# A change to a kernel

A Trainium2 kernel in raw Bass. Each change is traced through the code before it is run; then its result is given, and at the end why.

## The inputs

From the reference program:

~~~python
D_MODEL = 1024
BATCH = 1
SEQ = 128
DEPTH = 2
DEC_BATCH = 1
DEC_SEQ = 512
PAST_LEN = 128
GRID_W = 64
EPS = 1e-6
ROPE_BASE = 10000.0
Q_BLOCK = 128
N_BRANCH = 4
BRANCH_W = D_MODEL // 4
NA_HEADS = 4
NA_HEAD_DIM = 64
NA_KH = 8
NA_KW = 16
MLA_HEADS = 4
MLA_NOPE = 64
MLA_ROPE = 32
MLA_V = 64
MLA_Q_RANK = 384
MLA_KV_RANK = 256
DF_HEADS = 4
DF_HD = 32
DF_V = 64
SSM_HEADS = 4
SSM_P = 64
SSM_GROUPS = 2
SSM_N = 64
SSM_CONV = 3
SSM_CHUNK = 128
SSM_CONV_DIM = SSM_HEADS * SSM_P + 2 * SSM_GROUPS * SSM_N
N_EXPERTS = 16
EXPERT_FF = 1024
CAP_FACTOR = 2
IN_WIDTHS = (NA_HEADS * NA_HEAD_DIM, NA_HEADS * NA_HEAD_DIM, NA_HEADS * NA_HEAD_DIM,
             MLA_Q_RANK, MLA_KV_RANK, MLA_ROPE,
             DF_HEADS * 2 * DF_HD, DF_HEADS * 2 * DF_HD, DF_HEADS * DF_V,
             SSM_HEADS * SSM_P, SSM_HEADS * SSM_P, SSM_GROUPS * SSM_N, SSM_GROUPS * SSM_N, 2 * SSM_HEADS,
             N_BRANCH * D_MODEL)
IN_WIDTH = sum(IN_WIDTHS)
~~~

The reference program's inputs, by name, type and shape:

~~~text
x_prompt: float32 [1, 128, 1024]
x_sample: float32 [1, 512, 1024]
cache_na_k: float32 [1, 2, 128, 4, 64]
cache_na_v: float32 [1, 2, 128, 4, 64]
cache_mla_ckv: float32 [1, 2, 128, 256]
cache_mla_krope: float32 [1, 2, 128, 32]
cache_df_k: float32 [1, 2, 128, 4, 2, 32]
cache_df_v: float32 [1, 2, 128, 4, 64]
state_ssm: float32 [1, 2, 2, 4, 64, 64]
c: float32 [1, 1024]
c_ctx: float32 [1024]
mod_w: float32 [2, 1024, 6144]
mod_b: float32 [2, 6144]
norm1_g: float32 [2, 1024]
norm2_g: float32 [2, 1024]
w_in: float32 [2, 1024, 7080]
na_rel_bias: float32 [2, 4, 15, 31]
mla_q_norm_g: float32 [2, 384]
mla_kv_norm_g: float32 [2, 256]
mla_w_uq: float32 [2, 384, 384]
mla_w_ukv: float32 [2, 256, 512]
df_lambda: float32 [2, 4, 32]
df_subln_g: float32 [2, 64]
ssm_conv_w: float32 [2, 3, 512]
ssm_conv_b: float32 [2, 512]
ssm_dt_bias: float32 [2, 2, 4]
ssm_a_log: float32 [2, 2, 4]
ssm_d: float32 [2, 4]
ssm_norm_g: float32 [2, 256]
w_branch: float32 [2, 4, 256, 1024]
w_out: float32 [2, 1024, 1024]
router_w: float32 [2, 1024, 16]
exp_w_gate: float32 [2, 16, 1024, 1024]
exp_w_up: float32 [2, 16, 1024, 1024]
exp_w_down: float32 [2, 16, 1024, 1024]
final_norm_g: float32 [1024]
~~~

## The kernel

This version passes the check below. Parts that the changes do not touch are left out, as marked.

~~~python
import math
from contextlib import ExitStack, contextmanager
import numpy as np
import concourse.bass as bass
from concourse import mybir
F32 = mybir.dt.float32
F32R = mybir.dt.float32r
ALU = mybir.AluOpType
ACT = mybir.ActivationFunctionType
AXX = mybir.AxisListType.X
P = 128
D = 1024
KD = D // P
SAMPLE, PROMPT, CTX = 512, 128, 128
T = SAMPLE + PROMPT
NT = T // P
KEYS = SAMPLE + CTX + PROMPT
OWN_P = SAMPLE + CTX
DEPTH = 2
# ... lines 20 to 26 left out
SLOTS = CAP_S + CAP_P
# ... lines 28 to 35 left out
class Count:
    def __init__(self, sem):
        self.sem, self.n = sem, 0
# ... lines 39 to 42 left out
    def link(self, eng, ins):
        self.mark(ins)
        eng.wait_ge(self.sem, self.n)
class Load:
    def __init__(self, sem):
        self.sem, self.n = sem, 0
# ... lines 49 to 55 left out
def stage(nc):
    with ExitStack() as own:
        sems = []
        def sem(name):
            s = own.enter_context(nc.semaphore(name))
            sems.append(s.num)
            return s
        def sb(name, shape, dt=F32):
            return own.enter_context(nc.sbuf_tensor(name, shape, dt))
        block = ExitStack()
        b = block.enter_context(nc.Block())
# ... lines 67 to 69 left out
def layer_row(ap, layer):
    names = " ".join(f"d{i}" for i in range(len(ap.shape) - 1))
    first, rest = ("d0", names.split(" ", 1)[1] if " " in names else "")
    return ap[bass.ds(layer, 1)].rearrange(f"l {names} -> (l {first}) {rest}".strip())
def chunk_columns(vec):
    return vec.rearrange("(c p) -> p c", p=P)
# ... lines 76 to 91 left out
SX_S, SX_P = 1, SAMPLE + 3
def pcol(t):
    return t * P if t < NT - 1 else SAMPLE + 2
def build(nc, io):
    with ExitStack() as whole:
        def sb(name, shape, dt=F32):
            return whole.enter_context(nc.sbuf_tensor(name, shape, dt))
        g = {}
        g["ps"] = whole.enter_context(nc.psum_tensor("ps", [P, 8, 512], F32))
        g["cst"] = sb("cst", [P, C_END])
        g["x"] = sb("x", [P, KD, T])
        g["h"] = sb("h", [P, KD, T])
        g["vec"] = sb("vec", [P, V_END])
        g["cond"] = sb("cond", [P, KD, 2])
        g["mod"] = sb("mod", [P, 48, 2])
        g["gs1"] = sb("gs1", [P, KD, 2])
        g["gs2"] = sb("gs2", [P, KD, 2])
# ... lines 109 to 116 stand in the diff
        with nc.Fori(0, DEPTH) as layer:
            modulation(nc, io, g, layer)
            with ExitStack() as heads, ExitStack() as branches:
                in_weights = ExitStack()
                tensor(in_weights, "in_raw", IN_RAW, side="right")
                norm(nc, g, "n1", g["gs1"], g["mod"][:, 0:8, :], lambda sp: [load_in(sp, io, g, layer, i) for i in range(IN_RAW[1])])
                tensor(heads, "sx", [P, 4, SXW])
                tensor(heads, "sz", [P, 2, T])
                tensor(heads, "dtr", [P, NT, 8])
                with ExitStack() as attn:
                    tensor(attn, "kt", [P, K_N, KEYS])
                    tensor(attn, "qt", [P, 4, T])
                    tensor(attn, "v", [P, 6, 512])
                    tensor(attn, "cq", [P, 3, T])
                    projections(nc, io, g, layer)
                    in_weights.close()
                    tensor(branches, "br", [P, 4, 2, T], side="right")
                    for name, shape in (("qn", [P, 2, T]), ("qr", [P, T]), ("kn", [P, 2, KEYS]), ("mv", [P, 6, 256]),
                                        ("bias", [P, HEADS, 16, GRID_W])):
                        tensor(attn, name, shape)
                    latent_heads(nc, io, g, layer)
                    attention(nc, io, g, layer)
                tensor(branches, "merge_raw", MERGE_RAW, side="right")
                ssm(nc, io, g, layer)
                heads.close()
                merge(nc, io, g, layer)
            norm(nc, g, "n2", g["gs2"], g["mod"][:, 24:32, :])
            with ExitStack() as moe:
                tensor(moe, "expert_raw", EXPERT_RAW)
                tensor(moe, "rows", [SLOTS, NE], mybir.dt.uint32)
                tensor(moe, "weight", [SLOTS, NE])
                with ExitStack() as route:
                    for name, shape in (("htok", [P, NT, D]), ("pos", [P, NT, NE]), ("aff", [P, NT, NE])):
                        tensor(route, name, shape)
# ... lines 151 to 160 stand in the diff
    c, n = in_unit(i)
    sp.dma_start(g["in_raw"][:, i % 2, :, 0:n], layer_row(io["w_mix"], layer).rearrange("(k p) n -> p k n", p=P)[:, :, c:c + n]).then_inc(
        g["in_raw_loaded"][i % 2], 16)
GATE_UNITS, OUT_UNITS = 4 * KD // 2, KD // 2
def merge_loads(i):
    return 32 if i < GATE_UNITS else 16
def load_merge(sp, io, g, layer, i):
    raw, loaded, W = g["merge_raw"][:, i % 2], g["merge_raw_loaded"][i % 2], MERGE_RAW[3]
    if i < GATE_UNITS:
        w_gate = layer_row(io["w_in"], layer)[:, O_GATE:IN_W].rearrange("(k p) n -> p k n", p=P)
        n, c = divmod(i * W, D)
        sp.dma_start(raw[:, 0:KD], w_gate[:, :, i * W:(i + 1) * W]).then_inc(loaded, 16)
        w_branch = layer_row(io["w_branch"], layer).rearrange("n (k p) d -> n p k d", p=P)
        sp.dma_start(raw[:, KD:KD + 2], w_branch[n][:, :, c:c + W]).then_inc(loaded, 16)
    else:
        c = (i - GATE_UNITS) * W
        sp.dma_start(raw[:, 0:KD], layer_row(io["w_out"], layer).rearrange("(k p) n -> p k n", p=P)[:, :, c:c + W]).then_inc(loaded, 16)
EXPERT_UNITS = 6
def load_expert(sp, io, g, layer, e, matrix, half, slot):
    src = io[("exp_w_gate", "exp_w_up", "exp_w_down")[matrix]][bass.ds(layer, 1)]
    src = src[:, e:e + 1] if isinstance(e, int) else src[:, bass.ds(e, 1)]
    columns = slice(half * 512, (half + 1) * 512)
    sp.dma_start(g["expert_raw"][:, slot], src.rearrange("l e (k p) n -> p (l e k) n", p=P)[:, :, columns]).then_inc(
# ... lines 184 to 189 stand in the diff
            start_loads.start(sp, g["cst"][:], io["cst"])
# ... lines 191 to 202 stand in the diff
        th2 = sb("mod_tanh_gated", [P, KD, 2])
        sc = sb("mod_sc", [P, KD, 2])
# ... lines 205 to 228 stand in the diff
                    act.activation(whi[:, i % SPLIT], raw[:, n % RAW, KH * (i % 2):KH * (i % 2 + 1)], ACT.Copy).then_inc(w_hi_ready, 1)
        @block.tensor
        def _(pe):
            pe.wait_ge(silu.sem, 4)
            def columns(n):
                pe.wait_ge(rows_done, n + 1)
                for j in range(4 * n, 4 * n + 4):
                    last = pe.matmul(ps[:, 7, 2 * j:2 * j + 2], rows[:, j * P:(j + 1) * P], cst[0:4, C_PAIR:C_PAIR + 2],
                                     start=True, stop=True)
                last.then_inc(cols_done, 1)
            for n in range(NCH):
                if n >= 4:
                    pe.wait_ge(rows_done, n - 3)
                for i in (2 * n, 2 * n + 1):
                    pe.wait_ge(w_lo_ready, i + 1)
                    for kk in range(KH):
                        k = KH * (i % 2) + kk
# ... lines 246 to 250 left out
            columns(NCH - 1)
        @block.vector
        def _(v):
            v.wait_ge(tanh_done, 1)
            silu.link(v, v.scalar_tensor_tensor(out=th2[:], in0=th[:], scalar=1.0, in1=g["cond"][:], op0=ALU.add, op1=ALU.mult))
            silu.link(v, v.tensor_scalar(sc[:], th2[:], 0.5, None, ALU.mult))
            silu.link(v, v.tensor_copy(scs[:, :, 0:2], sc[:]))
            silu.link(v, v.tensor_tensor(scs[:, :, 2:4], sc[:], scs[:, :, 0:2].bitcast(F32), ALU.subtract))
# ... lines 259 to 261 left out
            for n in range(NCH):
                for i in (2 * n, 2 * n + 1):
                    v.wait_ge(w_hi_ready, i + 1)
                    v.tensor_tensor(wlo[:, i % SPLIT], raw[:, n % RAW, KH * (i % 2):KH * (i % 2 + 1)],
                                    whi[:, i % SPLIT].bitcast(F32), ALU.subtract).then_inc(w_lo_ready, 1)
                if n >= 1:
                    copy_rows(n - 1)
            copy_rows(NCH - 1)
            v.wait_ge(cols_done, NCH)
            v.wait_ge(vec_loaded, 16)
            silu.link(v, v.tensor_tensor(mod[:], ps[:, 7, 0:96].rearrange("p (a b) -> p a b", b=2),
                                         vec[:, V_MODB:V_MODB + 48].unsqueeze(2).broadcast_to([P, 48, 2]), ALU.add))
            for gs, first, gain in ((g["gs1"], 8, V_N1), (g["gs2"], 32, V_N2)):
                silu.mark(v.scalar_tensor_tensor(
                    out=gs[:], in0=mod[:, first:first + 8, :], scalar=1.0,
                    in1=vec[:, gain:gain + 8].unsqueeze(2).broadcast_to([P, KD, 2]), op0=ALU.add, op1=ALU.mult))
def norm(nc, g, name, gain, shift, fetch=None, store=None):
    ps, x, h, cst = g["ps"], g["x"], g["h"], g["cst"]
    with stage(nc) as (block, sem, sb):
# ... lines 281 to 289 left out
        def _(sp):
            if fetch:
                fetch(sp)
            if store is not None:
                for k in range(KD):
                    sp.wait_ge(h_ready, k + 1)
                    sp.dma_start(store[:, k], h[:, k]).then_inc(stored, 16)
                sp.wait_ge(stored, 16 * KD)
        @block.scalar
        def _(act):
# ... lines 300 to 305 left out
            if shift is not None:
                for k in range(KD):
                    act.wait_ge(xn_ready, k + 1)
                    act.activation(h[:, k, 0:SAMPLE], xn[:, k % 4, 0:SAMPLE], ACT.Identity,
                                   bias=shift[:, k, 0:1], scale=gain[:, k, 0:1]).then_inc(h_ready, 1)
# ... lines 311 to 340 left out
def projections(nc, io, g, layer):
    ps, h = g["ps"], g["h"]
    kt, qt, v_sb, sx, sz = g["kt"], g["qt"], g["v"], g["sx"], g["sz"]
    raw, raw_loaded = g["in_raw"], g["in_raw_loaded"]
    RAW, SPLIT, WV = 2, 2, IN_RAW[3]
# ... lines 346 to 361 left out
    with stage(nc) as (block, sem, sb):
# ... lines 363 to 366 left out
        h_hi_ready, h_lo_ready, w_hi_ready, w_lo_ready, ctx_loaded, chunk_done, copied_v, copied_a, pads = (
# ... lines 368 to 371 left out
        def _(sp):
            ctx.start(sp, kt[:, :, SAMPLE:OWN_P], layer_row(io["ctx_k"], layer))
            ctx.start(sp, v_sb[:, 4, :], layer_row(io["ctx_v"], layer))
            for i in range(RAW, NU):
                sp.wait_ge(w_lo_ready, i - RAW + 1)
# ... lines 377 to 379 left out
        def _(pe):
# ... lines 381 to 383 left out
            for i in range(FEATURE_CHUNKS):
                s, b = (i // 2) % SPLIT, 2 * (i % 4)
                cols = slice((i % 2) * P, (i % 2 + 1) * P)
                if i % 2 == 0:
                    pe.wait_ge(w_lo_ready, i // 2 + 1)
# ... lines 389 to 398 left out
            pe.wait_ge(w_lo_ready, NU)
# ... lines 400 to 432 left out
        def _(v):
            def split_lo(i):
                v.wait_ge(w_hi_ready, i + 1)
                n = width(i)
                v.tensor_tensor(wlo[:, i % SPLIT, :, 0:n], raw[:, i % RAW, :, 0:n],
                                whi[:, i % SPLIT, :, 0:n].bitcast(F32), ALU.subtract).then_inc(w_lo_ready, 1)
# ... lines 439 to 445 left out
        def _(act):
            def split_hi(i):
                act.wait_ge(raw_loaded[i % RAW], layer * (16 * NU // RAW) + 16 * (i // RAW + 1))
# ... lines 449 to 451 left out
                act.activation(whi[:, i % SPLIT, :, 0:n], raw[:, i % RAW, :, 0:n], ACT.Copy).then_inc(w_hi_ready, 1)
# ... lines 453 to 462 left out
def latent_heads(nc, io, g, layer):
    ps, cst, vec, kt, qt, cq = g["ps"], g["cst"], g["vec"], g["kt"], g["qt"], g["cq"]
    qn, qr, kn, mv = g["qn"], g["qr"], g["kn"], g["mv"]
    SPLIT = ((0, SAMPLE, 0), (SAMPLE, T, OWN_P))
    def pair(b, n=T):
        return ps[:, b:b + 2].rearrange("p a b -> p (a b)")[:, 0:n]
    with stage(nc) as (block, sem, sb):
# ... lines 470 to 482 left out
        units = []
        for c in range(3):
            dst = qn[:, c, :] if c < 2 else qr[:]
            units.append(([(dst, 0, T)], 3,
                          lambda k, c=c: wuq[:, k, c * P:(c + 1) * P], lambda k, a, z: cq[:, k, a:z], T))
        for c in range(2):
            units.append(([(kn[:, c, :], 0, KEYS)], 2,
                          lambda k, c=c: wukv[:, k, c * P:(c + 1) * P], lambda k, a, z: kt[:, K_CKV + k, a:z], KEYS))
        for t in range(6):
            units.append(([(mv[:, t, :], 0, 256)], 2,
                          lambda k, t=t: kt[:, K_CKV + k, t * P:(t + 1) * P], lambda k, a, z: wukv[:, k, 256 + a:256 + z], 256))
        NU = len(units)
# ... lines 495 to 497 left out
        def _(sp):
            sp.dma_start(g["bias"][:], layer_row(io["bias"], layer)).then_inc(bias_loaded, 16)
            up.start(sp, wuq[:], layer_row(io["w_uq"], layer).rearrange("(k p) n -> p k n", p=P))
            up.start(sp, wukv[:], layer_row(io["w_ukv"], layer).rearrange("(k p) n -> p k n", p=P))
            sp.wait_ge(normed.sem, 1 + 3 + 4)
            sp.dma_start(layer_row(io["new_k"], layer), kt[:, :, OWN_P:KEYS]).then_inc(out_done, 16)
            sp.dma_start(layer_row(io["new_v"], layer), g["v"][:, 5, :]).then_inc(out_done, 16)
# ... lines 505 to 512 left out
        def _(act):
# ... lines 514 to 521 left out
            for i in range(NU):
                act.wait_ge(up_done, i + 1)
                for dst, a, z in units[i][0]:
                    act.activation(dst, pair(2 * (i % 3), z), ACT.Copy).then_inc(up_copied, 1)
        @block.tensor
        def _(pe):
# ... lines 528 to 544 left out
            for i, (dsts, nk, lhs, rhs, n) in enumerate(units):
# ... lines 546 to 557 left out
        def _(v):
# ... lines 559 to 574 left out
            normed.link(v, v.reciprocal(rstd[:], rstd[:]))
            for c in range(3):
                normed.mark(v.scalar_tensor_tensor(out=cq[:, c, :], in0=cq[:, c, :], scalar=vec[:, V_QG + c:V_QG + c + 1],
                                                   in1=rstd[:, 0, :], op0=ALU.mult, op1=ALU.mult))
            for c in range(2):
                for a, z, ka in SPLIT:
                    dst = kt[:, K_CKV + c, ka:ka + z - a]
                    normed.mark(v.scalar_tensor_tensor(out=dst, in0=dst, scalar=vec[:, V_KVG + c:V_KVG + c + 1],
# ... lines 583 to 585 left out
def attention(nc, io, g, layer):
    ps, cst, vec, kt, qt, br = g["ps"], g["cst"], g["vec"], g["kt"], g["qt"], g["br"]
    qn, qr, kn, mv, vv, bias = g["qn"], g["qr"], g["kn"], g["mv"], g["v"], g["bias"]
    NA, MLA, DF = range(3)
    units = []
    for branch in (NA, MLA, DF):
        for hd in range(HEADS):
            lo, c = 64 * (hd % 2), hd // 2
            for t in range(NT):
                for comp in range(2 if branch == DF else 1):
                    if branch == NA:
                        parts = [(qt[lo:lo + 64, c, :], kt[lo:lo + 64, K_NA + c, :])]
                    elif branch == MLA:
                        parts = [(qn[lo:lo + 64, c, :], kn[lo:lo + 64, c, :]),
                                 (qr[32 * hd:32 * hd + 32, :], kt[32 * hd:32 * hd + 32, K_KR, :])]
                    else:
                        d0 = lo + 32 * comp
                        parts = [(qt[d0:d0 + 32, 2 + c, :], kt[d0:d0 + 32, K_DF + c, :])]
                    vals = mv[:, :, 64 * hd:64 * hd + 64] if branch == MLA else \
                        vv[:, :, (256 if branch == DF else 0) + 64 * hd:(256 if branch == DF else 0) + 64 * hd + 64]
                    units.append(dict(branch=branch, hd=hd, t=t, comp=comp, parts=parts, vals=vals,
                                      scale=(64 ** -0.5, 96 ** -0.5, 32 ** -0.5)[branch],
                                      biased=branch == NA and t < NT - 1,
                                      last=branch != DF or comp == 1,
                                      keys=(0, OWN_P) if t < NT - 1 else (OWN_P, KEYS)))
    NU = len(units)
    outs, n = [], 0
    for u in units:
# ... lines 614 to 619 stand in the diff
        x = units[u]
        lo = 64 * (x["hd"] % 2)
        return (br[lo:lo + 64, x["branch"], x["hd"] // 2, x["t"] * P:(x["t"] + 1) * P],
                ps[lo:lo + 64, 6 + outs[u] % 2, 0:P])
    with stage(nc) as (block, sem, sb):
        biased = sb("biased_scores", [P, 2, OWN_P])
        prob = sb("prob", [P, 3, OWN_P])
        pt = sb("prob_turned", [P, 2, OWN_P])
        mx = sb("row_max", [P, 2])
        nm = sb("neg_max", [P, 2])
        rowsum = sb("row_sum", [P, 3])
        rec = sb("row_rec", [P, 3])
        lp = sb("lam_prod", [P, 2, 32])
        ls = sb("lam_sum", [P, 2])
        le = sb("lam_exp", [P, 2])
        ld = sb("lam_diff", [P, 1])
        neglam = sb("neg_lam", [P, 1])
        sub = sb("sub_gain", [P, 1])
# ... lines 638 to 646 stand in the diff
        @block.tensor
# ... lines 648 to 654 stand in the diff
                    z = min(a + 512, k1)
                    dst = scores(u, z - k0)[:, a - k0:z - k0]
                    for i, (q, k) in enumerate(x["parts"]):
                        last = pe.matmul(dst, q[:, x["t"] * P:(x["t"] + 1) * P], k[:, a:z],
                                         start=(i == 0), stop=(i == len(x["parts"]) - 1))
                last.then_inc(scores_done, 1)
            def turn(u):
                x = units[u]
                pe.wait_ge(prob_ready, u + 1)
                if outs[u] >= 1:
                    pe.wait_ge(turned_copied, outs[u])
                for b in range((x["keys"][1] - x["keys"][0]) // P):
                    last = pe.transpose(ps[:, 4:6].rearrange("p a b -> p (a b)")[:, b * P:(b + 1) * P],
                                        prob[:, u % 3, b * P:(b + 1) * P], cst[:, C_ID:C_ID + P])
                last.then_inc(turned, 1)
            def values(u):
                x = units[u]
# ... lines 672 to 679 left out
            for i in range(NU + 3):
                if i < NU:
                    score(i)
                if 2 <= i < NU + 2 and units[i - 2]["last"]:
                    turn(i - 2)
                if i >= 3 and units[i - 3]["last"]:
# ... lines 686 to 692 left out
        def _(act):
            act.wait_ge(lam_sum_ready, 1)
            act.activation(le[:], ls[:], ACT.Exp).then_inc(lam_exp_ready, 1)
            for i in range(NU + 2):
                if i < NU:
                    x = units[i]
                    n = x["keys"][1] - x["keys"][0]
                    act.wait_ge(neg_max_ready, i + 1)
                    if i >= 3 and units[i - 3]["last"]:
                        act.wait_ge(turned, outs[i - 3] + 1)
                    elif i >= 3:
                        act.wait_ge(prob_ready, i - 1)
                    src = biased[:, i % 2, 0:n] if x["biased"] else scores(i, n)
                    act.activation(prob[:, i % 3, 0:n], src, ACT.Exp, bias=nm[:, i % 2:i % 2 + 1],
                                   scale=1.0 if x["biased"] else x["scale"],
                                   accum_out=rowsum[:, i % 3:i % 3 + 1]).then_inc(exp_done, 1)
                if i >= 2 and units[i - 2]["last"]:
                    u = i - 2
                    n = units[u]["keys"][1] - units[u]["keys"][0]
# ... lines 712 to 721 left out
        def _(v):
            lam = vec[:, V_LAM:V_LAM + 128].rearrange("p (a b d) -> p a b d", a=2, b=2)
            chain.link(v, v.tensor_tensor(lp[:], lam[:, :, 0, :], lam[:, :, 1, :], ALU.mult))
            v.tensor_reduce(ls[:], lp[:], AXX, ALU.add).then_inc(lam_sum_ready, 1)
            chain.mark(v.tensor_scalar(sub[:], vec[:, V_SUB:V_SUB + 1], vec[:, V_LI + 1:V_LI + 2], None, ALU.mult))
            v.wait_ge(lam_exp_ready, 1)
            chain.link(v, v.tensor_tensor(ld[:], le[:, 1:2], le[:, 0:1], ALU.subtract))
            chain.link(v, v.tensor_tensor(neglam[:], ld[:], vec[:, V_LI:V_LI + 1], ALU.subtract))
            def maximum(u):
                x = units[u]
                n = x["keys"][1] - x["keys"][0]
                v.wait_ge(scores_done, u + 1)
                if u >= 2:
                    v.wait_ge(exp_done, u - 1)
                src = scores(u, n)
                if x["biased"]:
                    off = 7 - 2 * x["t"]
# ... lines 739 to 745 stand in the diff
                                None, ALU.mult).then_inc(neg_max_ready, 1)
            def normalise(u):
                x = units[u]
                n = x["keys"][1] - x["keys"][0]
                v.wait_ge(exp_done, u + 1)
                r = rec[:, u % 3:u % 3 + 1]
                chain.link(v, v.reciprocal(r, rowsum[:, u % 3:u % 3 + 1]))
                if x["comp"] == 1:
                    chain.link(v, v.tensor_tensor(r, r, neglam[:, 0:1], ALU.mult))
                    v.wait_ge(prob_ready, u)
                    v.scalar_tensor_tensor(out=prob[:, u % 3, 0:n], in0=prob[:, u % 3, 0:n], scalar=r, in1=prob[:, (u - 1) % 3, 0:n],
                                           op0=ALU.mult, op1=ALU.add).then_inc(prob_ready, 1)
                else:
                    v.tensor_scalar(prob[:, u % 3, 0:n], prob[:, u % 3, 0:n], r, None, ALU.mult).then_inc(prob_ready, 1)
            def copy_out(u):
                if units[u]["last"]:
                    v.wait_ge(out_done, outs[u] + 1)
                    dst, src = out_place(u)
                    v.tensor_copy(dst, src).then_inc(out_copied, 1)
# ... lines 765 to 775 left out
            chain.link(v, v.reciprocal(droot[:], droot[:]))
            chain.mark(v.scalar_tensor_tensor(out=br[:, DF], in0=br[:, DF], scalar=sub[:, 0:1], in1=droot[:],
                                              op0=ALU.mult, op1=ALU.mult))
def ssm(nc, io, g, layer):
    ps, cst, vec, sx, sz, br = g["ps"], g["cst"], g["vec"], g["sx"], g["sz"], g["br"]
# ... lines 781 to 783 left out
    with stage(nc) as (block, sem, sb):
# ... lines 785 to 808 left out
        chain = Count(sem("ssm_vector_chain"))
# ... lines 810 to 816 left out
        def _(sp):
            sp.dma_start(state[:, 0], layer_row(io["state"], layer)).then_inc(state_loaded, 16)
# ... lines 819 to 821 left out
            sp.dma_start(layer_row(io["new_state"], layer), state[:, 1]).then_inc(state_out, 16)
            sp.wait_ge(state_out, 16)
        @block.scalar
        def _(act):
            act.activation(ea[:], vec[:, V_ALOG:V_ALOG + 8], ACT.Exp)
            act.wait_ge(dt_arg, 1)
            act.activation(dte[:], dtn[:], ACT.Exp).then_inc(dt_exp, 1)
            act.activation(thz[:], sz[:], ACT.Tanh, scale=0.5).then_inc(z_tanh, 1)
            act.wait_ge(conv_ready, 1)
            act.activation(th[:], xc[:], ACT.Tanh, scale=0.5).then_inc(conv_tanh, 1)
# ... lines 832 to 928 left out
        def _(v):
            link = lambda ins: chain.link(v, ins)
            link(v.tensor_tensor(dtu[:], g["dtr"][:], vec[:, V_DTB:V_DTB + 8].unsqueeze(1).broadcast_to([P, NT, 8]), ALU.add))
            link(v.tensor_scalar(dtn[:], dtu[:], -1.0, None, ALU.mult))
            v.tensor_tensor(dtn[:], dtu[:], dtn[:], ALU.min).then_inc(dt_arg, 1)
            for c in range(4):
                w = [vec[:, V_CW + 4 * tap + c:V_CW + 4 * tap + c + 1] for tap in range(3)]
                link(v.tensor_scalar(xc[:, c], sx[:, c, 0:CW], w[0], vec[:, V_CB + c:V_CB + c + 1], ALU.mult, ALU.add))
                link(v.scalar_tensor_tensor(out=xc[:, c], in0=sx[:, c, 1:1 + CW], scalar=w[1], in1=xc[:, c], op0=ALU.mult, op1=ALU.add))
                ins = v.scalar_tensor_tensor(out=xc[:, c], in0=sx[:, c, 2:2 + CW], scalar=w[2], in1=xc[:, c], op0=ALU.mult, op1=ALU.add)
                if c == 3:
                    ins.then_inc(conv_ready, 1)
                else:
                    chain.mark(ins)
# ... lines 943 to 945 left out
            link(v.tensor_scalar(th[:], th[:], 0.5, 0.5, ALU.mult, ALU.add))
            v.tensor_tensor(xc[:], xc[:], th[:], ALU.mult).then_inc(conv_silu, 1)
            v.wait_ge(dt_ln, 1)
            link(v.scalar_tensor_tensor(out=dt[:], in0=dtu[:], scalar=0.0, in1=dtl[:], op0=ALU.max, op1=ALU.add))
# ... lines 950 to 952 left out
            link(v.tensor_scalar(thz[:], thz[:], 0.5, 0.5, ALU.mult, ALU.add))
            link(v.tensor_tensor(sz[:], sz[:], thz[:], ALU.mult))
            v.wait_ge(conv_silu, 1)
            for c in range(2):
                for t0, t1, src in ((0, SAMPLE, 0), (SAMPLE, T, SAMPLE + 2)):
                    chain.mark(v.tensor_scalar(y[:, c, t0:t1], xc[:, c, src:src + t1 - t0],
                                               vec[:, V_SD + c:V_SD + c + 1], None, ALU.mult))
            v.wait_ge(cum_done, 1)
            cum = ps[:, 2, 0:40].rearrange("p (d a b) -> p a d b", d=2, a=NT)
            chain.mark(v.tensor_scalar(nac[:].rearrange("p a (d b) -> p a d b", d=2), cum, -1.0, None, ALU.mult))
# ... lines 963 to 968 left out
            link(v.memset(state[:, 1], 0.0))
# ... lines 970 to 981 left out
            def mixing(s):
# ... lines 983 to 985 left out
                link(v.tensor_tensor(we[:, h], we[:, h], dt[:, t, 4 * dr:4 * dr + 4], ALU.mult))
                chain.mark(v.tensor_tensor(xw[:, h], xtok[:, t, 0:256].rearrange("p (a b) -> p a b", a=4),
# ... lines 988 to 993 left out
            def update(s):
# ... lines 995 to 1001 left out
                for gr in range(2):
                    lo = 64 * gr
                    for m in range(2):
                        hd = 2 * gr + m
                        st = state[lo:lo + 64, t // 4, dr, m, :]
                        ins = v.scalar_tensor_tensor(out=st, in0=st, scalar=e0[lo:lo + 64, s % 3, hd, lc:lc + 1],
# ... lines 1008 to 1010 left out
                        else:
                            chain.mark(ins)
# ... lines 1013 to 1024 left out
            link(v.reciprocal(yroot, yroot))
            for c in range(2):
                chain.mark(v.scalar_tensor_tensor(out=br[:, 3, c, :], in0=y[:, c, :], scalar=vec[:, V_SG + c:V_SG + c + 1],
                                                  in1=yroot, op0=ALU.mult, op1=ALU.mult))
def merge(nc, io, g, layer):
    ps, x, h, br, mod = g["ps"], g["x"], g["h"], g["br"], g["mod"]
    raw, raw_loaded = g["merge_raw"], g["merge_raw_loaded"]
    RAW, SPLIT, PER = 2, 2, 2
# ... lines 1033 to 1042 left out
    with stage(nc) as (block, sem, sb):
# ... lines 1044 to 1053 left out
        (h_hi_ready, h_lo_ready, br_hi_ready, br_lo_ready, w_hi_ready, w_lo_ready, added, mix_hi_ready, mix_lo_ready,
         gate_done, proj_done, tanh_done, gated, out_done, x_added) = (
            sem("merge_" + n) for n in (
                "h_hi_ready", "h_lo_ready", "br_hi_ready", "br_lo_ready", "w_hi_ready", "w_lo_ready", "added", "mix_hi_ready",
                "mix_lo_ready", "gate_done", "proj_done", "tanh_done", "gated", "out_done", "x_added"))
        chain = Count(sem("merge_vector_chain"))
        total = sum(merge_loads(i) for i in range(0, NU, RAW))
        loaded = [sum(merge_loads(b) for b in range(i % RAW, i + 1, RAW)) for i in range(NU)]
        assert total == loaded[-1] == loaded[-2]
        def chunk_weights(split, c):
            rows = KD + 2 if c < NC else KD
            return split[:, c % SPLIT, 0:rows], raw[:, c // PER % RAW, 0:rows, (c % PER) * P:(c % PER + 1) * P]
# ... lines 1066 to 1068 left out
        def _(sp):
            for i in range(RAW, NU):
                sp.wait_ge(w_lo_ready, PER * (i - RAW + 1))
                load_merge(sp, io, g, layer, i)
        @block.tensor
        def _(pe):
# ... lines 1075 to 1078 left out
            for u, (n, d) in enumerate(chunks):
                s = u % SPLIT
                pe.wait_ge(w_lo_ready, u + 1)
# ... lines 1082 to 1099 left out
            for d in range(KD):
                s = (NC + d) % SPLIT
                pe.wait_ge(w_lo_ready, NC + d + 1)
                if d >= 4:
                    pe.wait_ge(x_added, d - 3)
                elif d >= 2:
# ... lines 1106 to 1116 left out
        def _(act):
            def split_hi(c):
                act.wait_ge(raw_loaded[c // PER % RAW], layer * total + loaded[c // PER])
# ... lines 1120 to 1122 left out
                elif last >= 0:
                    act.wait_ge(proj_done, last + 1)
                hi, src = chunk_weights(whi, c)
                act.activation(hi, src, ACT.Copy).then_inc(w_hi_ready, 1)
# ... lines 1127 to 1137 left out
            for u, (n, d) in enumerate(chunks):
# ... lines 1139 to 1141 left out
                elif u >= 3:
                    act.wait_ge(gated, u - 2)
                act.activation(halves(th[:, u % 3]), pair(2 * (u % 2)), ACT.Tanh, scale=0.5).then_inc(tanh_done, 1)
# ... lines 1145 to 1151 left out
        def _(v):
            def split_lo(c):
                v.wait_ge(w_hi_ready, c + 1)
                (lo, src), (hi, _) = chunk_weights(wlo, c), chunk_weights(whi, c)
                v.tensor_tensor(lo, src, hi.bitcast(F32), ALU.subtract).then_inc(w_lo_ready, 1)
# ... lines 1157 to 1159 left out
            chain.mark(v.tensor_scalar(half_gate[:], mod[:, 16:16 + KD, :], 0.5, None, ALU.mult))
# ... lines 1161 to 1189 left out
def router(nc, io, g, layer):
    ps, cst, h, htok, pos, aff = g["ps"], g["cst"], g["h"], g["htok"], g["pos"], g["aff"]
    with stage(nc) as (block, sem, sb):
# ... lines 1193 to 1205 left out
        rw_loaded, rows_done, rows_copied, logits_done, tok_turned, tok_copied, arg_ready, exp_done, aff_ready, aff_turned, slot_ready, slot_turned = (
            sem("router_" + n) for n in ("w_loaded", "rows_done", "rows_copied", "logits_done", "tok_turned", "tok_copied", "arg_ready", "exp_done",
                                         "aff_ready", "aff_turned", "slot_ready", "slot_turned"))
        zero_ready, rows_out = sem("zero_ready"), sem("rows_out")
        chain = Count(sem("router_vector_chain"))
        @block.sync
        def _(sp):
            sp.dma_start(rw[:], layer_row(io["router_w"], layer).rearrange("(k p) n -> p k n", p=P)).then_inc(rw_loaded, 16)
# ... lines 1214 to 1256 left out
        def _(act):
            act.wait_ge(arg_ready, 1)
            act.activation(e[:], e[:], ACT.Exp).then_inc(exp_done, 1)
# ... lines 1260 to 1264 left out
        def _(v):
            link = lambda ins: chain.link(v, ins)
            logits = ps[:, 6, 0:NT * NE].rearrange("p (a b) -> p a b", a=NT)
            chain.mark(v.memset(ones[:], 1.0))
# ... lines 1269 to 1271 left out
            link(v.tensor_reduce(mx[:], logits, AXX, ALU.max))
            v.tensor_tensor(e[:], logits, mx[:].unsqueeze(2).broadcast_to([P, NT, NE]), ALU.subtract).then_inc(arg_ready, 1)
            v.wait_ge(exp_done, 1)
            link(v.tensor_reduce(su[:], e[:], AXX, ALU.add))
            link(v.reciprocal(rc[:], su[:]))
            v.tensor_tensor(aff[:, :, 0:NE], e[:], rc[:].unsqueeze(2).broadcast_to([P, NT, NE]), ALU.mult).then_inc(aff_ready, 1)
            v.wait_ge(aff_turned, 1)
            link(v.tensor_copy(left[:], ps[0:NE, 4:6].rearrange("p a b -> p (a b)")[:, 0:T]))
            for a, z, cap, off in ((0, SAMPLE, CAP_S, 0.0), (SAMPLE, T, CAP_P, float(CAP_S))):
                for _r in range(cap // 8):
                    link(v.max(out=top[:], in_=left[:, a:z]))
                    link(v.match_replace(out=left[:, a:z], in_to_replace=top[:], in_values=left[:, a:z], imm_value=-1.0))
                link(v.tensor_scalar(chosen[:, a:z], left[:, a:z], 0.0, None, ALU.is_lt))
                link(v.tensor_tensor_scan(cum[:, a:z], ones[:, a:z], chosen[:, a:z], 0.0, ALU.mult, ALU.add))
                link(v.scalar_tensor_tensor(out=slot[:, a:z], in0=cum[:, a:z], scalar=off, in1=chosen[:, a:z],
# ... lines 1287 to 1289 left out
            chain.mark(v.tensor_copy(pos[:, :, 0:NE], ps[:, 7, 0:NT * NE].rearrange("p (a b) -> p a b", a=NT)))
class LoopCount:
    def __init__(self, sem, i, per, base=0):
        self.sem, self.i, self.per, self.base, self.n = sem, i, per, base, 0
# ... lines 1294 to 1296 left out
    def link(self, eng, ins):
        self.mark(ins)
        eng.wait_ge(self.sem, self.i * self.per + (self.base + self.n))
# ... lines 1300 to 1332 left out
def experts(nc, io, g, layer):
    ps, cst, rows, weight = (g[n] for n in ("ps", "cst", "rows", "weight"))
    RAW, SPLIT, KH = EXPERT_RAW[1], 4, KD // 2
# ... lines 1336 to 1338 left out
    raw, raw_loaded = g["expert_raw"], g["expert_raw_loaded"]
# ... lines 1340 to 1347 left out
    with stage(nc) as (block, sem, sb):
        whi = sb("w_hi", [P, SPLIT, KH, 512], F32R)
        wlo = sb("w_lo", [P, SPLIT, KH, 512], F32R)
# ... lines 1351 to 1354 left out
        place = g["h"][0:SLOTS].rearrange("p a b -> p (a b)")
        xe = place[:, 0:2 * D].rearrange("p (a b) -> p a b", a=2)
        ye = place[:, 2 * D:4 * D].rearrange("p (a b) -> p a b", a=2)
        hid = place[:, 4 * D:4 * D + FF]
# ... lines 1359 to 1371 left out
        def _(sp):
            def load(e, matrix, half, slot):
                load_expert(sp, io, g, layer, e, matrix, half, slot)
            def expert(e, q, j, before_last, last_one):
                if last_one:
                    return
                for u in range(UNITS):
                    sp.wait_ge(lo_ready, halves(e, u + 1))
                    slot = part(j, u) % RAW
                    if u < NEXT0:
                        load(e, DOWN, u, slot)
                    elif u < DOWN0:
                        load(e + 1, UP, u - NEXT0, slot)
                    elif before_last:
# ... lines 1386 to 1393 left out
        def _(pool):
            def gather(e):
                pool.indirect_dma_start(out=xe[:, e % 2, :], out_offset=None, in_=io["tok_rows"],
                                        in_offset=bass.IndirectOffsetOnAxis(rows[:, e:e + 1], 0)).then_inc(xe_loaded[e % 2], 16)
# ... lines 1398 to 1400 left out
            for e in range(NE):
# ... lines 1402 to 1405 left out
                pool.indirect_dma_start(out=io["sum_rows"], out_offset=bass.IndirectOffsetOnAxis(rows[:, e:e + 1], 0),
# ... lines 1407 to 1410 left out
        def _(pe):
# ... lines 1412 to 1417 left out
            def unit(e, j, u, bank, hi, lo):
                for kh in range(2):
                    s = (2 * part(j, u) + kh) % SPLIT
                    pe.wait_ge(lo_ready, halves(e, u) + (kh + 1))
                    for k in range(KH * kh, KH * kh + KH):
                        w = k % KH
# ... lines 1424 to 1458 left out
        def _(act):
            def split_hi(e, q, j, u):
                i = part(j, u)
                act.wait_ge(raw_loaded[i % RAW], layer * (16 * NE * UNITS // RAW) + (q * (16 * 2 * UNITS // RAW) + 16 * (i // RAW + 1)))
                for kh in range(2):
                    act.wait_ge(split_free, halves(e, u) + (kh + 1))
                    act.activation(whi[:, (2 * i + kh) % SPLIT], raw[:, i % RAW, KH * kh:KH * kh + KH], ACT.Copy).then_inc(hi_ready, 1)
# ... lines 1466 to 1468 left out
            def gate(multiplied):
                act.wait_ge(split_free, multiplied + SPLIT)
                act.activation(hid, pair(0, SLOTS, FF), ACT.Tanh, scale=0.5).then_inc(gate_tanh, 1)
            def expert(e, q, j, before_last, last_one):
# ... lines 1473 to 1488 left out
                act.activation(ye[:, j, :], pair(6, SLOTS, D), ACT.Copy, scale=weight[:, bass.ds(e, 1)] if not isinstance(e, int)
# ... lines 1490 to 1502 left out
        def _(v):
            def split_lo(e, j, u):
                i = part(j, u)
                for kh in range(2):
                    s = (2 * i + kh) % SPLIT
                    v.wait_ge(hi_ready, halves(e, u) + (kh + 1))
                    v.tensor_tensor(wlo[:, s], raw[:, i % RAW, KH * kh:KH * kh + KH], whi[:, s].bitcast(F32),
# ... lines 1510 to 1527 left out
                v.wait_ge(hhi_ready, e + 1)
                v.tensor_tensor(hlo[:].rearrange("p (a b) c -> p a (b c)", a=2), turned(6),
                                hhi[:].bitcast(F32).rearrange("p (a b) c -> p a (b c)", a=2), ALU.subtract).then_inc(hlo_ready, 1)
                if not last_one:
                    split_lo(e, j, DOWN0 + 1)
                    gate(e + 2)
                    split_lo(e, j, UNITS)
                    split_lo(e, j, UNITS + 1)
                    if before_last:
                        split_lo(e, j, UNITS + 2)
                        split_lo(e, j, UNITS + 3)
                    else:
                        tokens_lo(e + 3, j)
            for u in range(-LEAD, 0):
                split_lo(0, 0, u)
            tokens_lo(1, 0)
            split_lo(0, 0, UP0)
            split_lo(0, 0, UP0 + 1)
# ... lines 1546 to 1554 stand in the diff
        @block.sync
# ... lines 1556 to 1561 stand in the diff
                pe.wait_ge(loaded[t], 16)
                if t >= 4:
                    pe.wait_ge(x_added, t - 3)
                for k in range(KD):
                    last = pe.transpose(ps[:, 2 * (t % 4) + k // 4, (k % 4) * P:(k % 4 + 1) * P],
                                        tok[:, t, k * P:(k + 1) * P], cst[:, C_ID:C_ID + P])
                last.then_inc(tok_turned, 1)
        @block.vector
        def _(v):
            for t in range(NT):
                grp = int(t == NT - 1)
                v.wait_ge(tok_turned, t + 1)
                for k in range(KD):
                    dst = x[:, k, t * P:(t + 1) * P]
                    last = v.scalar_tensor_tensor(out=dst, in0=ps[:, 2 * (t % 4) + k // 4, (k % 4) * P:(k % 4 + 1) * P],
# ... lines 1577 to 1583 stand in the diff
    c[:, C_ID:C_ID + P] = i == j
    c[:, C_LE:C_LE + P] = i <= j
    c[:, C_GE:C_GE + P] = i >= j
    c[:, C_ROT:C_ROT + P] = np.where((i == j + 1) & (j % 2 == 0), -1.0, 0.0) + np.where((i == j - 1) & (j % 2 == 1), 1.0, 0.0)
    c[:, C_BLK:C_BLK + P] = i // 64 == j // 64
    c[:, C_ONE:C_ONE + P] = 1.0
    c[:, C_SLOT:C_SLOT + SLOTS] = np.arange(SLOTS)
    col, kc = np.arange(P)[:, None] % GRID_W, np.arange(GRID_W)[None, :]
    start = np.clip(col - 8, 0, GRID_W - 16)
    c[:, C_WIN:C_WIN + GRID_W] = np.where((kc >= start) & (kc < start + 16), 0.0, -1e30)
    quarter = ROPE // 4
    inv = (10000.0 ** (-np.arange(quarter, dtype=np.float32) / quarter)).astype(np.float32)
    f = (np.arange(P) % ROPE) // 2
    tok = np.arange(SAMPLE)
    at = np.where(f[:, None] < quarter, (tok // GRID_W)[None, :], (tok % GRID_W)[None, :]).astype(np.float32)
    angle = at * inv[f % quarter][:, None]
    c[:, C_COS:C_COS + SAMPLE] = np.cos(angle)
# ... lines 1601 to 1604 left out
def lay_out(a):
    L = DEPTH
# ... lines 1607 to 1616 left out
    o["fin"] = a["final_norm_g"].reshape(KD, P).T
    lam_init = np.array([[0.8 - 0.6 * math.exp(-0.3 * i), 1.0 - (0.8 - 0.6 * math.exp(-0.3 * i))] for i in range(L)], np.float32)
    cw = a["ssm_conv_w"].reshape(L, 3, 4, P).transpose(0, 3, 1, 2).reshape(L, P, 12)
    o["vec"] = np.concatenate([
# ... lines 1621 to 1635 left out
    for i in range(L):
        rows.append(np.concatenate([
# ... lines 1638 to 1649 left out
    for n in ("mod_w", "w_in", "w_out", "w_branch", "router_w", "exp_w_gate", "exp_w_up", "exp_w_down"):
        o[n] = a[n]
    return {n: np.ascontiguousarray(v) for n, v in o.items()}
OUTS = {"y": (P, KD, T), "new_k": (DEPTH, P, K_N, PROMPT), "new_v": (DEPTH, PROMPT, 512), "new_state": (DEPTH, P, 2, 2, 64)}
def collect(r):
    y, nk, nv, ns = (np.asarray(r[f"out_{n}"]) for n in OUTS)
    L = DEPTH
# ... lines 1657 to 1668 left out
    io = {n: nc.dram_tensor(f"in_{n}", a.shape, mybir.dt.from_np(a.dtype), kind="ExternalInput").ap() for n, a in arrays.items()}
    for n, shape in OUTS.items():
        io[n] = nc.dram_tensor(f"out_{n}", shape, F32, kind="ExternalOutput").ap()
    for n in ("tok_rows", "sum_rows"):
        io[n] = nc.dram_tensor(n, (T, D), F32).ap()
# ... lines 1674 to 1676 left out
~~~

## The check

Each version is built for the chip and then run in the instruction-level simulator with its race detector on. The run must end, and the outputs must be finite and agree with the reference within bounds. A version can fail by a data race, a semaphore race, a deadlock, NaN or inf, wrong values, a read of memory that it has not written, or a refusal by the build. The simulator fills memory that was never written with NaN and refuses most reads of bytes that still belong to an earlier tile.

## Change 1, to the kernel above

~~~diff
--- before.py
+++ after.py
@@ -109,8 +109,10 @@
         g["fin"] = sb("fin", [P, KD])
         g["xe_loaded"] = [whole.enter_context(nc.semaphore(f"xe_loaded{i}")) for i in range(2)]
         g["rows_added"] = whole.enter_context(nc.semaphore("rows_added"))
-        for name in ("in_raw_loaded", "merge_raw_loaded", "expert_raw_loaded"):
-            g[name] = [whole.enter_context(nc.semaphore(f"{name}{i}")) for i in range(4 if name[0] == "e" else 2)]
+        for name, slots in (("mod_raw_loaded", 4), ("in_raw_loaded", 2), ("merge_raw_loaded", 2), ("expert_raw_loaded", 4)):
+            g[name] = [whole.enter_context(nc.semaphore(f"{name}{i}")) for i in range(slots)]
+        with nc.sbuf_tensor("mod_raw", MOD_RAW, F32) as place:
+            g["mod_raw"] = place
         def tensor(scope, name, shape, dt=F32, side=None):
             g[name] = scope.enter_context(nc.sbuf_tensor(name, shape, dt, side=side))
         begin(nc, io, g)
@@ -151,10 +153,16 @@
                     router(nc, io, g, layer)
                     choose(nc, io, g)
                 experts(nc, io, g, layer)
-            add_experts(nc, io, g)
-        finish(nc, io, g)
+            add_experts(nc, io, g, layer)
+        with nc.sbuf_tensor("mod_raw_last", MOD_RAW, F32):
+            finish(nc, io, g)
+MOD_RAW = [P, 4, KD, 512]
 IN_RAW, MERGE_RAW, EXPERT_RAW = [P, 2, KD, 2 * P + 4], [P, 2, KD + 2, 2 * P], [P, 4, KD, 512]
 FEATURE_UNITS = FEATURE_CHUNKS // 2
+def load_mod(sp, io, g, layer, n):
+    src = io["mod_w"][bass.ds(layer, 1)] if not isinstance(layer, int) else io["mod_w"][layer:layer + 1]
+    sp.dma_start(g["mod_raw"][:, n % 4], src.rearrange("l (k p) n -> p (l k) n", p=P)[:, :, n * 512:(n + 1) * 512]).then_inc(
+        g["mod_raw_loaded"][n % 4], 16)
 def in_unit(i):
     return (i * 2 * P, 2 * P) if i < FEATURE_UNITS else (M_V + (i - FEATURE_UNITS) * IN_RAW[3], IN_RAW[3])
 def load_in(sp, io, g, layer, i):
@@ -184,6 +192,7 @@
         g["expert_raw_loaded"][slot], 16)
 def begin(nc, io, g):
     with stage(nc) as (block, sem, sb):
+        sb("mod_raw_begin", MOD_RAW)
         start_loads = Load(sem("start_loads"))
         @block.sync
         def _(sp):
@@ -191,12 +200,15 @@
             start_loads.start(sp, g["x"][:], io["x"])
             start_loads.start(sp, g["cond"][:], io["cond"])
             start_loads.start(sp, g["fin"][:], io["fin"])
+            for n in range(MOD_RAW[1]):
+                load_mod(sp, io, g, 0, n)
             sp.wait_ge(start_loads.sem, start_loads.total)
 def modulation(nc, io, g, layer):
     ps, vec, mod, cst = g["ps"], g["vec"], g["mod"], g["cst"]
-    NCH, RAW, SPLIT, KH = 12, 4, 4, KD // 2
+    raw, raw_loaded = g["mod_raw"], g["mod_raw_loaded"]
+    NCH, RAW, SPLIT, KH = 12, MOD_RAW[1], 4, KD // 2
     with stage(nc) as (block, sem, sb):
-        raw = sb("mod_w_raw", [P, RAW, KD, 512])
+        sb("mod_raw_place", MOD_RAW)
         whi = sb("mod_w_hi", [P, SPLIT, KH, 512], F32R)
         wlo = sb("mod_w_lo", [P, SPLIT, KH, 512], F32R)
         th = sb("mod_tanh", [P, KD, 2])
@@ -205,24 +217,20 @@
         scs = sb("mod_sc_split", [P, KD, 4], F32R)
         rows = sb("mod_rows", [4, NCH * 512])
         vec_loaded = sem("vec_loaded")
-        w_loaded = [sem(f"mod_w_loaded{i}") for i in range(RAW)]
         w_hi_ready, w_lo_ready, half_done, tanh_done, rows_done, cols_done = (
             sem(n) for n in ("mod_w_hi_ready", "mod_w_lo_ready", "mod_half_done", "mod_tanh_done", "mod_rows_done", "mod_cols_done"))
         silu = Count(sem("mod_silu"))
-        src = layer_row(io["mod_w"], layer).rearrange("(k p) n -> p k n", p=P)
         @block.sync
         def _(sp):
-            for n in range(NCH):
-                if n >= RAW:
-                    sp.wait_ge(w_lo_ready, 2 * (n - RAW + 1))
-                sp.dma_start(raw[:, n % RAW], src[:, :, n * 512:(n + 1) * 512]).then_inc(w_loaded[n % RAW], 16)
-                if n == 0:
-                    sp.dma_start(vec[:], layer_row(io["vec"], layer)).then_inc(vec_loaded, 16)
+            sp.dma_start(vec[:], layer_row(io["vec"], layer)).then_inc(vec_loaded, 16)
+            for n in range(RAW, NCH):
+                sp.wait_ge(w_lo_ready, 2 * (n - RAW + 1))
+                load_mod(sp, io, g, layer, n)
         @block.scalar
         def _(act):
             act.activation(th[:], g["cond"][:], ACT.Tanh, scale=0.5).then_inc(tanh_done, 1)
             for n in range(NCH):
-                act.wait_ge(w_loaded[n % RAW], 16 * (n // RAW + 1))
+                act.wait_ge(raw_loaded[n % RAW], layer * (16 * NCH // RAW) + 16 * (n // RAW + 1))
                 for i in (2 * n, 2 * n + 1):
                     if i >= SPLIT:
                         act.wait_ge(half_done, i - SPLIT + 1)
@@ -614,6 +622,10 @@
         outs.append(n)
         n += u["last"]
     NO = n
+    reads, n = [], 0
+    for u in units:
+        n += u["biased"]
+        reads.append(n)
     def scores(u, n):
         return ps[:, 2 * (u % 2):2 * (u % 2) + 2].rearrange("p a b -> p (a b)")[:, 0:n]
     def out_place(u):
@@ -638,9 +650,9 @@
         dsq = sb("df_sq", [P, 2, T])
         dms = sb("df_ms", [P, 2, T])
         droot = sb("df_root", [P, 2, T])
-        (lam_sum_ready, lam_exp_ready, scores_done, neg_max_ready, exp_done, prob_ready,
+        (scores_read, lam_sum_ready, lam_exp_ready, scores_done, neg_max_ready, exp_done, prob_ready,
          turned, turned_copied, out_done, out_copied, df_sq_ready, df_sums_done, df_ms_ready, df_root_ready) = (
-            sem(n) for n in ("lam_sum_ready", "lam_exp_ready", "scores_done",
+            sem(n) for n in ("scores_read", "lam_sum_ready", "lam_exp_ready", "scores_done",
                              "neg_max_ready", "exp_done", "prob_ready", "prob_turned_done", "turned_copied", "out_done",
                              "out_copied", "df_sq_ready", "df_sums_done", "df_ms_ready", "df_root_ready"))
         chain = Count(sem("attention_vector_chain"))
@@ -648,7 +660,9 @@
         def _(pe):
             def score(u):
                 x = units[u]
-                if u >= 2:
+                if u >= 2 and units[u - 2]["biased"]:
+                    pe.wait_ge(scores_read, reads[u - 2])
+                elif u >= 2:
                     pe.wait_ge(exp_done, u - 1)
                 k0, k1 = x["keys"]
                 for a in range(k0, k1, 512):
@@ -739,7 +753,8 @@
                     chain.mark(v.scalar_tensor_tensor(
                         out=biased[:, u % 2, 0:SAMPLE], in0=src[:, 0:SAMPLE], scalar=x["scale"],
                         in1=bias[:, x["hd"], off:off + ROWS, :].rearrange("p a b -> p (a b)"), op0=ALU.mult, op1=ALU.add))
-                    chain.link(v, v.tensor_scalar(biased[:, u % 2, SAMPLE:n], src[:, SAMPLE:n], x["scale"], None, ALU.mult))
+                    v.tensor_scalar(biased[:, u % 2, SAMPLE:n], src[:, SAMPLE:n], x["scale"], None, ALU.mult).then_inc(scores_read, 1)
+                    v.wait_ge(scores_read, reads[u])
                     src = biased[:, u % 2, 0:n]
                 chain.link(v, v.tensor_reduce(mx[:, u % 2:u % 2 + 1], src, AXX, ALU.max))
                 v.tensor_scalar(nm[:, u % 2:u % 2 + 1], mx[:, u % 2:u % 2 + 1], -1.0 if x["biased"] else -x["scale"],
@@ -1546,9 +1561,10 @@
             gate(1)
             tokens_lo(2, 1)
             each_pair(v, expert)
-def add_experts(nc, io, g):
+def add_experts(nc, io, g, layer):
     ps, cst, x, mod = g["ps"], g["cst"], g["x"], g["mod"]
     with stage(nc) as (block, sem, sb):
+        sb("mod_raw_end", MOD_RAW)
         tok = sb("sum_tok", [P, NT, D])
         loaded = [sem(f"sum_loaded{t}") for t in range(NT)]
         tok_turned, x_added = sem("sum_turned"), sem("sum_added")
@@ -1556,6 +1572,8 @@
         def _(sp):
             for t in range(NT):
                 sp.dma_start(tok[:, t, :], io["sum_rows"][t * P:(t + 1) * P, :]).then_inc(loaded[t], 16)
+            for n in range(MOD_RAW[1]):
+                load_mod(sp, io, g, (layer + 1) % DEPTH, n)
         @block.tensor
         def _(pe):
             for t in range(NT):
@@ -1577,7 +1595,10 @@
                                                   scalar=mod[:, 40 + k, grp:grp + 1], in1=dst, op0=ALU.mult, op1=ALU.add)
                 last.then_inc(x_added, 1)
 def finish(nc, io, g):
-    norm(nc, g, "nf", g["fin"], None, store=io["y"])
+    def wait_mod(sp):
+        for n in range(MOD_RAW[1]):
+            sp.wait_ge(g["mod_raw_loaded"][n], 16 * (DEPTH * 3 + 1))
+    norm(nc, g, "nf", g["fin"], None, fetch=wait_mod, store=io["y"])
 def constants():
     c = np.zeros((P, C_END), np.float32)
     i, j = np.arange(P)[:, None], np.arange(P)[None, :]
~~~

### Trace

**Step 1. The diff, hunk by hunk.**
- `build`: four global semaphores `mod_raw_loaded0..3`; a handle `g["mod_raw"]` of `[P, 4, KD, 512]`, whose scope closes at once.
- Loop tail: `add_experts` gets `layer`; `finish` runs under `mod_raw_last`.
- `load_mod`: one DMA from `mod_w` into slot `n % 4`, 16 on that slot's semaphore.
- `begin`: reserves `mod_raw_begin` and issues loads 0..3 of layer 0.
- `modulation`: reserves `mod_raw_place`, loads only 4..11, and ScalarE waits on the global semaphores.
- `attention`: list `reads`, semaphore `scores_read`; PE's wait before `score(u)` changes after a biased unit; one `chain.link` is replaced.
- `add_experts`: reserves `mod_raw_end`, loads 0..3 of `(layer + 1) % DEPTH`.
- `finish`: SP waits for the last four loads.

**Step 2. Do all the reservations have the handle's address?** The handle is taken after `fin`, on the default side, then released. `begin` has `sb("mod_raw_begin", MOD_RAW)` as its first tensor. In the loop, `modulation` runs before any `tensor(...)`, and its first `sb` is `mod_raw_place`. `add_experts` stands after the `moe` stack has closed, with `mod_raw_end` first. `mod_raw_last` comes with the loop stacks closed. `in_raw`, `merge_raw` and `br` use `side="right"` and are closed at these points. Each reservation therefore begins directly after `fin`, with the same 4·8·512·4 = 65,536 bytes per partition. The allocator's code is not printed; stack-like placement is what the scopes give.

**Step 3. Can another tensor land there while loads fly?** From `begin` the next code is `modulation`; from `add_experts` it is either `modulation` after the back edge or `finish`. All three hold the area. `add_experts` places `sum_tok` (5·1024·4 = 20,480 bytes) after the reservation. `norm` "n1" may reuse the area only after modulation has consumed chunks 0..11. No reuse precedes completion.

**Step 4. Are earlier users of the area finished when `add_experts` writes it?** The `moe` tensors, `expert_raw` first, lay there. The experts' readers are in a block that ended, and the old `add_experts` already wrote `tok` by DMA at that base in a new block. The last expert makes no loads (`if last_one: return`), and the preceding ones must have arrived before ScalarE split them. Nothing remains in flight into the area on the printed lines.

**Step 5. Semaphore values.** Slot 0 receives, in order: `begin` 16; layer 0 chunks 4 and 8, giving 32 and 48; `add_experts` 64; layer 1 chunks 4 and 8, giving 80 and 96; final `add_experts` 112. ScalarE waits for `layer * 48 + 16 * (n // 4 + 1)`: layer 0, n=0: 16; n=8: 48; layer 1, n=0: 64; n=11 on slot 3: 96. `finish` waits for 16·(2·3+1) = 112. All values match.
Could two DMAs in flight share one semaphore? The Trainium skill warns of that in its DMA page. Load n=4 waits for `w_lo_ready` 2, which follows both splits of chunk 0, which follow the wait for load 0. Load 11 waits for 2·8 = 16, chunk 7 consumed. The next `add_experts` load follows the consumption of chunks 8..11. Only one load per slot is outstanding.

**Step 6. Operand of `load_mod`.** Layer 0 in `begin` is an int and takes `[0:1]`. Source `[1, 1024, 6144]` becomes `[128, 8, 512]` for each n, matching `g["mod_raw"][:, n % 4]`. n=11 ends at 6144 = 12·512. The form is that of `load_expert` with its `(l e k)`. In `add_experts` the index is `(layer + 1) % DEPTH`, giving 1 then 0, inside bounds. Whether the expression type takes `%` is not shown by any line; sums and products of loop values are. Layer 0 reloaded at the end is unused and is waited for.

**Step 7. Vec load and removed lines.** `vec` now goes first on SP. Its previous readers belonged to ended blocks, and VectorE still has `v.wait_ge(vec_loaded, 16)` before the first read. The raw slot's reuse wait, `2 * (n - RAW + 1)`, is kept.

**Step 8. Space.** `modulation` has the same buffers as before. `finish` holds 64 KiB plus one norm stage, where modulation itself holds 64 KiB of raw, 32 + 32 KiB of splits and 24 KiB of rows. `begin` and `add_experts` are also smaller than that.

**Step 9. PE overwriting scores.** For head 0 of NA, units 0..3 are biased and unit 4 is not. `reads` = 1, 2, 3, 4, 4, 5, ... for units 0..5. `score(2)` waits `scores_read` ≥ 1, incremented by unit 0's `tensor_scalar` over columns 512..639. Unit 0's other PSUM reader is the `scalar_tensor_tensor` over 0..511, issued just before. ScalarE reads `biased`, not PSUM, so it holds no bank. `score(6)` follows unbiased unit 4 and waits `exp_done` ≥ 5. `score(7)` follows unit 5 and waits for 5. After NA, every unit uses `exp_done`.
Is the first reader finished when the second increments? VectorE is a strict FIFO by the skill's PSUM page. The passing `add_experts` also lets PE rewrite banks after only the eighth op's `last.then_inc(x_added, 1)`, with seven earlier readers unmarked, so the checker accepts this order.

**Step 10. The reduce after the removed link.** `tensor_reduce` reads `biased[:, u % 2, 0:n]`, written by both ops. The old wait covered both counts. The new `v.wait_ge(scores_read, reads[u])` waits only on the second. The skill's vector page warns that DRAIN does not make a same-engine read-after-write safe; the measured hazard disappears with a semaphore or one intervening op. Here the `tensor_scalar` intervenes for the first writer, and its completion is waited for, with the first op ahead of it in the FIFO. The second writer is waited for directly. The pair is ordered by the same reasoning as step 9. `chain` now counts the STT and the reduce; the reduce's link waits for both, and Python's count follows.

**Step 11. What else did PE's old `exp_done` wait protect?** `biased[u % 2]` and `nm[u % 2]` are guarded by `maximum`'s own `exp_done` wait for u−1. `prob` slots are guarded by ScalarE's `turned` or `prob_ready` waits, and the transposes still wait for `prob_ready`. The operands of the score matmuls are constant in this stage. Nothing depended on the removed wait.

**Step 12. Progress.** `score(u)` now needs VectorE's first two ops of unit u−2, which lie earlier than the exp that it formerly required. Each `exp_done` wait of PE that remains is old. No new cycle arises. In `finish`, SP's 112 is met by loads already issued.

**Step 13. Weighing.** No failure was found. The riskiest accesses are the reduce over `biased`, closed by `v.wait_ge(scores_read, reads[u])` together with queue order, and the prefetch across released handles, closed by the matching first reservations and the wait `layer * (16 * NCH // RAW) + ...`. The residual doubts are the `%` expression and how the simulator treats the released handle. The forecast is a pass.

Verdict before the run: it passes the check (chance of passing: 84 in 100).

### Result

The version passed the check.

## Why change 1 passed

A near version failed with a data race:

~~~text
RaceCondition: Single-core race (core 0)
WRITE(nf_sq) without proper synchronization with prior op WRITE(mod_raw) that updates mod_raw_loaded0 to 112, but this WRITE only waited on mod_raw_loaded0 >= 96. The prior op is SDMA packets on HWDGE queue of SP (qSPDynamicHW) engines 0,1,2,3,4,5,6,7,8,9,10,11,12,13,14,15 (#368 on engine 0).
[cut]
~~~

From that version to this one:

~~~diff
--- before.py
+++ after.py
@@ -155,5 +155,6 @@
                 experts(nc, io, g, layer)
             add_experts(nc, io, g, layer)
-        finish(nc, io, g)
+        with nc.sbuf_tensor("mod_raw_last", MOD_RAW, F32):
+            finish(nc, io, g)
 MOD_RAW = [P, 4, KD, 512]
 IN_RAW, MERGE_RAW, EXPERT_RAW = [P, 2, KD, 2 * P + 4], [P, 2, KD + 2, 2 * P], [P, 4, KD, 512]
@@ -622,4 +623,8 @@
         n += u["last"]
     NO = n
+    reads, n = [], 0
+    for u in units:
+        n += u["biased"]
+        reads.append(n)
     def scores(u, n):
         return ps[:, 2 * (u % 2):2 * (u % 2) + 2].rearrange("p a b -> p (a b)")[:, 0:n]
@@ -646,7 +651,7 @@
         dms = sb("df_ms", [P, 2, T])
         droot = sb("df_root", [P, 2, T])
-        (lam_sum_ready, lam_exp_ready, scores_done, neg_max_ready, exp_done, prob_ready,
+        (scores_read, lam_sum_ready, lam_exp_ready, scores_done, neg_max_ready, exp_done, prob_ready,
          turned, turned_copied, out_done, out_copied, df_sq_ready, df_sums_done, df_ms_ready, df_root_ready) = (
-            sem(n) for n in ("lam_sum_ready", "lam_exp_ready", "scores_done",
+            sem(n) for n in ("scores_read", "lam_sum_ready", "lam_exp_ready", "scores_done",
                              "neg_max_ready", "exp_done", "prob_ready", "prob_turned_done", "turned_copied", "out_done",
                              "out_copied", "df_sq_ready", "df_sums_done", "df_ms_ready", "df_root_ready"))
@@ -656,5 +661,7 @@
             def score(u):
                 x = units[u]
-                if u >= 2:
+                if u >= 2 and units[u - 2]["biased"]:
+                    pe.wait_ge(scores_read, reads[u - 2])
+                elif u >= 2:
                     pe.wait_ge(exp_done, u - 1)
                 k0, k1 = x["keys"]
@@ -747,5 +754,6 @@
                         out=biased[:, u % 2, 0:SAMPLE], in0=src[:, 0:SAMPLE], scalar=x["scale"],
                         in1=bias[:, x["hd"], off:off + ROWS, :].rearrange("p a b -> p (a b)"), op0=ALU.mult, op1=ALU.add))
-                    chain.link(v, v.tensor_scalar(biased[:, u % 2, SAMPLE:n], src[:, SAMPLE:n], x["scale"], None, ALU.mult))
+                    v.tensor_scalar(biased[:, u % 2, SAMPLE:n], src[:, SAMPLE:n], x["scale"], None, ALU.mult).then_inc(scores_read, 1)
+                    v.wait_ge(scores_read, reads[u])
                     src = biased[:, u % 2, 0:n]
                 chain.link(v, v.tensor_reduce(mx[:, u % 2:u % 2 + 1], src, AXX, ALU.max))
~~~

The place most easily broken is the last prefetch. `add_experts` of layer 1 issues `load_mod(sp, io, g, (layer + 1) % DEPTH, n)` and no line of its own waits for those four loads. Slot 0's semaphore reaches 16 + 48 + 48 = 112 with it, while the last wait before `finish` is `layer * (16 * NCH // RAW) + 16 * (n // RAW + 1)` = 48 + 48 = 96 for chunk 8.

The near version has the same `wait_mod` in `finish`, but that wait runs on SP alone. Without a reservation, `norm`'s own buffers took the released address, and another engine's write of `nf_sq` had only seen 96. The message gives exactly this pair: WRITE(nf_sq) against WRITE(mod_raw) at 112, waited at 96. `with nc.sbuf_tensor("mod_raw_last", MOD_RAW, F32):` moves the norm buffers off those bytes, so no engine other than SP needs the 112.

The same rule, read from the code, covers the other crossings: `sb("mod_raw_begin", MOD_RAW)`, `sb("mod_raw_place", MOD_RAW)` and `sb("mod_raw_end", MOD_RAW)` each come first in their stage. In attention, `scores_read` follows the last VectorE read of the biased unit's PSUM banks, and ScalarE reads `biased` instead.

The trace in hindsight. The forecast was right. Steps 2 and 3 decided it: every stage entered with loads in flight reserves the area, `finish` included. Step 5's 112 and 96 recount correctly and are the two values in the near message. One sentence of step 9 is false: "After NA, every unit uses `exp_done`". Unit 20, the first MLA unit, follows the biased NA unit 18 (head 3, t = 3), so `score(20)` waits `scores_read` ≥ `reads[18]` = 16; only from unit 21 on is every wait on `exp_done`. The slip is harmless, because the banks that `score(20)` overwrites were last read by unit 18's two VectorE ops, which that wait covers.

Step 13 names the reservations but not that `wait_mod` binds SP only, which is what makes the last one necessary. Step 8's claim for `finish` rests on the left-out norm buffers, and step 2 on unprinted allocator placement. The pass settles the doubts over `%` on the loop value and the released handle, and shows that the checker accepts the new order of steps 9 and 10. What the chip does is not run.

To carry over. When a DMA prefetch outlives the stage that issues it, check that every following stage reserves the target bytes until its completion is waited for. A wait on SP alone does not order another engine's writes to reused bytes.
